# A change to a kernel

A Trainium2 kernel in raw Bass. Each change is traced through the code before it is run; then its result is given, and at the end why.

## The inputs

From the reference program:

~~~python
D_MODEL = 1024
BATCH = 1
SEQ = 256
DEPTH = 1
PLE_DIM = 256
D_FF = 2816
MLA_HEADS = 8
MLA_NOPE = 64
MLA_ROPE = 32
MLA_QK = MLA_NOPE + MLA_ROPE
MLA_V = 64
MLA_Q_RANK = 256
MLA_KV_RANK = 128
ROPE_THETA = 10000.0
DIFF_HEADS = 4
DIFF_QK = 64
DIFF_V = 2 * DIFF_QK
MIX_WIDTH = MLA_HEADS * MLA_V + DIFF_HEADS * DIFF_V
IN_SIZES = (MLA_Q_RANK, MLA_KV_RANK, MLA_ROPE,
            DIFF_HEADS * 2 * DIFF_QK, DIFF_HEADS * 2 * DIFF_QK, DIFF_HEADS * DIFF_V)
N_IN = sum(IN_SIZES)
IN_OFFSETS = [int(v) for v in np.cumsum(IN_SIZES)[:-1]]
Q_BLOCK = 128
EPS = 1e-6
DEPTH_2 = 2
N_EVEN = (DEPTH_2 + 1) // 2
N_ODD = DEPTH_2 // 2
HG_HEADS = 4
HG_DK = 128
HG_DV = 128
HG_WIDTH = HG_HEADS * HG_DK
HG_CHUNK = 32
CV_CH = D_MODEL - HG_HEADS * HG_DV
CV_K = 31
IN_COLS = 4 * HG_WIDTH + 2 * CV_CH
POOL_WINDOWS = (2, 4, 8, 16)
POOL_GROUPS = len(POOL_WINDOWS)
POOL_CH = D_MODEL // POOL_GROUPS
MEM_LEN = 256
XA_HEADS = 4
XA_DH = D_MODEL // XA_HEADS
LN_EPS = 1e-5
RMS_EPS = 1e-6
def setup_inputs(seed=0):
    out = dict(first_inputs(seed))
    for name, value in second_inputs(seed + 1).items():
        if name != "x":
            out[name + "_2"] = value
    return out
def setup_inputs(seed=0):
    import zlib
    import numpy as np
    out = dict(_drawn_inputs(seed))
    spreads = {}
    factors = {'g_ffn1': 5.415,
     'g_mix': 3.133,
     'g_q_lat': 8.0,
     'g_kv_lat': 8.0,
     'g_mla_q': 8.0,
     'g_mla_k': 8.0,
     'g_diff_q': 6.005,
     'g_diff_k': 6.309,
     'g_diff_sub': 5.774,
     'g_ffn2': 7.943,
     'g_ple_in': 8.0,
     'b_ple_gate': 8.0,
     'g_ple_out': 6.263,
     'lb_param_2': 6.795,
     'mem_ln_g_2': 8.0,
     'mem_ln_b_2': 5.492,
     'hg_norm_g_2': 8.0,
     'cv_b_2': 64.0,
     'cv_ln_g_2': 64.0,
     'cv_ln_b_2': 64.0,
     'pool_scale_2': 8.0}
    for name, (base, spread) in spreads.items():
        noise = np.random.default_rng([zlib.crc32(name.encode()), seed]).standard_normal(out[name].shape)
        drawn = base * np.exp(spread * noise) if base else spread * noise
        out[name] = __import__('jax').numpy.asarray(drawn.astype(out[name].dtype))
    for name, factor in factors.items():
        out[name] = (out[name] * factor).astype(out[name].dtype)
    return out
~~~

## The kernel

This version passes the check below. Parts that the changes do not touch are left out, as marked.

~~~python
import math
from contextlib import ExitStack
import numpy as np
import concourse.bass as bass
from concourse import mybir
F32 = mybir.dt.float32
F32R = mybir.dt.float32r
I32 = mybir.dt.int32
ALU = mybir.AluOpType
ACT = mybir.ActivationFunctionType
AX_X = mybir.AxisListType.X
P = 128
S = 256
D = 1024
DC = D // P
# ... lines 16 to 20 left out
HG_HEADS, HG_CHUNK = 4, 32
NCHUNK = S // HG_CHUNK
CV_CH, CV_K = 512, 31
CC = CV_CH // P
POOL_WINDOWS = (2, 4, 8, 16)
BAND = P + max(POOL_WINDOWS)
XA_HEADS = 4
ALPHA = 4 ** 0.25
LN_EPS, RMS_EPS = 1e-5, 1e-6
LAMBDA_INIT = 0.8 - 0.6 * math.exp(0.0)
SCALE_MLA = (NOPE + ROPE) ** -0.5
SCALE_DIFF = DIFF_QK ** -0.5
SCALE_XA = (D // XA_HEADS) ** -0.5
# ... lines 34 to 36 left out
BLK = TILES * P
RAW = 7
RING = 5
FFN_BLOCKS = 3 * FJ
AHEAD = 2
LATER = RAW - 4
WARM = 10
HALF = D // 2
# ... lines 45 to 56 left out
LAT = Q_RANK + KV_RANK + ROPE
# ... lines 58 to 60 left out
QK = NOPE + ROPE
OUT_K = ((0, 1), (2, 4), (5, 6), (7, 3))
AB_OUT = XA_OUT = ((0, 0), (0, 1), (1, 0), (0, 2), (0, 3), (1, 1), (1, 2), (1, 3))
LAYOUT = [("ffn1", FFN_BLOCKS), ("w_in", 12), ("kvup", 1), ("w_dv", 4), ("mem0a", 2), ("qup", 2), ("mem0c", 14),
          ("w_out", 8), ("ffn2", 4), ("ple_proj", 2), ("ffn2b", FFN_BLOCKS - 4), ("mem1a", 2), ("ple_gate", 8), ("ab_in", 20), ("ab_g", 4), ("mem1b", 4), ("ab_out", 8), ("mem1c", 2), ("xa_q0", 8), ("xa_o0", 8),
          ("ffn3", FFN_BLOCKS - AHEAD), ("mem1d", 2), ("pool", 2), ("mem1e", 6),
          ("xa_q1", 8), ("xa_o1", 8), ("ffn4", FFN_BLOCKS - AHEAD)]
FIRST = {}
COUNT = dict(LAYOUT)
NB = 0
# ... lines 71 to 77 stand in the diff
FIRST_CUT = (0, FIRST_W + HALF, FIRST_W + BLK + 2 * S, FIRST_W + BLK + 6 * S)
def first_x(c):
    return 8 + c * S + (0 if c < 2 else BLK)
def loads_of(b):
    return 16 * (b // RAW + (1 if b % RAW else 0))
# ... lines 83 to 127 left out
def pool_bands():
    t, parts = np.arange(P)[:, None], []
# ... lines 130 to 135 left out
def build(nc, x_d, first_d, mem_d, pT, prm_d, id_d, cst_d, late_d, row_d, w_d, out):
    with ExitStack() as ctx:
# ... lines 138 to 141 left out
        PB = [ctx.enter_context(nc.psum_tensor(f"bank{i}", [P, 512], F32)) for i in range(8)]
        w_raw = sb("w_raw", [P, RAW, BLK])
        w_hi = sb("w_hi", [P, RING, BLK], F32R)
        w_lo = sb("w_lo", [P, RING, BLK], F32R)
        xs = sb("xs", [P, DC, 2, S])
        x_hl = sb("x_hl", [P, DC, 2, S], F32R)
        x_hi, x_lo = x_hl[:, :, 0, :], x_hl[:, :, 1, :]
# ... lines 149 to 154 left out
        ident = sb("ident", [P, P])[:]
# ... lines 156 to 158 left out
        ones = sb("ones", [P, P])[:]
        rstd = sb("rstd", [P, S])
        rlat = sb("rlat", [P, 512])
        rv = sb("rv", [P, 512])
# ... lines 163 to 165 left out
        ARENA = 10368
# ... lines 167 to 184 left out
        hg_over, pool_over = scaled[:, 0:4], scaled[:, 4:12]
# ... lines 186 to 192 left out
        def flat(ap):
            return ap.rearrange("p a b -> p (a b)")
# ... lines 195 to 198 left out
        def region(at, *shape):
            n = 1
            for k in shape:
                n *= k
            v = arena[:, at:at + n]
            assert at + n <= ARENA
            if len(shape) == 2:
                v = v.rearrange("p (a b) -> p a b", b=shape[1])
            if len(shape) == 3:
                v = v.rearrange("p (a b c) -> p a b c", b=shape[1], c=shape[2])
            return v, at + n
        q_mla, at = region(0, 8, S)
        k_mla, at = region(at, 8, S)
        v_mla, at = region(at, 2, 512)
        dq, at = region(at, 4, S)
        dk, at = region(at, 4, S)
        dv, at = region(at, 2, 512)
        lat_n, s4 = region(at, 2, LAT)
        sq_b, _ = region(s4, 2, 512)
        lat_sqs, _ = region(s4, 2, LAT)
        sq_q, _ = region(ARENA - 8 * 2 * QK, 2, 2, 4 * QK)
        d_out, _ = region(at, 4, S)
# ... lines 221 to 233 left out
        xa_e, at = region(8 * S, 4, 2, S)
        xa_pt, at = region(at, 2, 2, S)
        ahead_raw, _ = region(at, AHEAD, BLK)
        ahead_hi = [flat(h_hi[:, 4 * k:4 * k + 4, :]) for k in range(AHEAD)]
        ahead_lo = [flat(h_lo[:, 4 * k:4 * k + 4, :]) for k in range(AHEAD)]
        sg, _ = region(0, 2, 512)
        hf, _ = region(2 * 512, 2, 512)
        diag, at = region(4 * 512, 2, P)
        p_raw, at = region(at, 2, S)
        pp, at = region(at, 8, S)
        pp_sq, at = region(at, 8, S)
        gate, at = region(at, 8, S)
        UB = S + CV_K - 1
        NG = HG_HEADS * NCHUNK
        ub, at = region(0, CC, UB)
        conv, at = region(at, CC, S)
        ag, at = region(at, CC, S)
        s0 = at
        logf, at = region(at, HG_HEADS, S)
        eb, _ = region(s0, HG_HEADS, S)
        sc, _ = region(s0, 2, 512)
# ... lines 255 to 261 stand in the diff
        hv, at = region(at, 2, 512)
# ... lines 263 to 271 stand in the diff
        xq = q_mla
        first, _ = region(18 * S, FIRST_CUT[-1])
        first_w = first[:, FIRST_W:FIRST_W + BLK]
        late, _ = region(28 * S, 4 * (BAND + P) + D)
        pool_gain = late[:, 4 * (BAND + P):]
# ... lines 277 to 280 left out
        def sems(names):
            return [sem(n) for n in names.split()]
        x_in = [sem(f"x_in{k}") for k in range(2)]
        first_in = [sem(f"first_in{k}") for k in range(3)]
        mem_in, p_in, prm_in, cst_in, out_done, ones_set = sems("mem_in p_in prm_in cst_in out_done ones_set")
        f_sg, f_h, f_t, f_hh, f_hl = sems("f_sg f_h f_t f_hh f_hl")
        xt_ready, xt_ps, ss_ready, rs_ready, dg_ready, rb_ps, rb_ready = sems(
            "xt_ready xt_ps ss_ready rs_ready dg_ready rb_ps rb_ready")
        raw_in = [sem(f"raw_in{k}") for k in range(RAW)]
        hi_ready, lo_ready, block_done, vec_chain = sems("hi_ready lo_ready block_done vec_chain")
        res_ready, xh_ready, xl_ready, y_ready, na_ready, nd_ready, xn_ready, xd_ready, over_alpha = sems(
            "res_ready xh_ready xl_ready y_ready na_ready nd_ready xn_ready xd_ready over_alpha")
        proj_sq, var_ready, lat_norm, lat_t, lat_hi, lat_lo, v_up, vup_evac, dv_evac = sems(
            "proj_sq var_ready lat_norm lat_t lat_hi lat_lo v_up vup_evac dv_evac")
        dq_sum, dq_n, dq_t, diff_evac, dk_n, dk_t = sems(
            "dq_sum dq_n dq_t diff_evac dk_n dk_t")
        f_gu, k_n, kr_n, k_t, k_evac, q_rot, q_t, q_up = sems("f_gu k_n kr_n k_t k_evac q_rot q_t q_up")
        mem_stat, mem_xn, mem_t, mem_g, mem_hi, mem_lo, mem_evac = sems("mem_stat mem_xn mem_t mem_g mem_hi mem_lo mem_evac")
        lam_prod, lam_ps, le_ready, bias_in, lb_ready = sems("lam_prod lam_ps le_ready bias_in lb_ready")
        s_ps, s_biased, s_max, s_exp, s_prob, t_ps, t_copy, o_ps = sems("s_ps s_biased s_max s_exp s_prob t_ps t_copy o_ps")
        mla_hi, mla_lo, do_sq, do_stat, do_rows, do_bc, do_n, do_hi, do_lo = sems(
            "mla_hi mla_lo do_sq do_stat do_rows do_bc do_n do_hi do_lo")
        pin_hi, pin_lo, pp_evac, pp_sqr, pp_sum, pp_stat, pp_var, gate_z, gate_sig = sems(
            "pin_hi pin_lo pp_evac pp_sqr pp_sum pp_stat pp_var gate_z gate_sig")
# ... lines 305 to 312 stand in the diff
        xq_evac, xo_hi, xo_lo, late_in, pool_w, pool_ps, pool_hi, pool_lo, zt_ps = sems(
            "xq_evac xo_hi xo_lo late_in pool_w pool_ps pool_hi pool_lo zt_ps")
        ahead_in, ahead_h, ahead_l = sems("ahead_in ahead_h ahead_l")
        row_in, y_set = sems("row_in y_set")
        LN = {v: k for k, v in enumerate((5, 6, 7, 8, 9, 10))}
        ROOTS = (("rms", 0), "mem", ("rms", 1), "lat", ("rms", 2), ("rms", 3), "ho", "conv",
                 *((v, t) for v in LN for t in range(2)))
        ROOT = {name: k + 1 for k, name in enumerate(ROOTS)}
        FFN3, FFN4 = FIRST["ffn3"] - AHEAD, FIRST["ffn4"] - AHEAD
# ... lines 322 to 357 left out
        def half(bank, k):
            return PB[bank][:, (k % 2) * S:(k % 2) * S + S]
# ... lines 360 to 393 left out
        def _(sp):
            for k in range(4):
                if k < 3:
                    cut = slice(*FIRST_CUT[k:k + 2])
                    sp.dma_start(first[:, cut], first_d[:, cut]).then_inc(first_in[k], 16)
# ... lines 399 to 404 stand in the diff
                if b == 7:
                    sp.dma_start(ident, id_d).then_inc(prm_in, 16)
                    sp.dma_start(prm[:], prm_d).then_inc(prm_in, 16)
                if b == 8:
                    sp.dma_start(mem_tok, mem_d).then_inc(mem_in, 16)
                if b == 12:
                    sp.dma_start(cst[:], cst_d).then_inc(cst_in, 16)
                if b - LATER in AHEAD_AT:
                    l, free = AHEAD_AT[b - LATER]
                    sp.wait_ge(block_done, free)
                    for k in range(AHEAD):
                        sp.dma_start(ahead_raw[:, k, :], w_d[NB + AHEAD * l + k]).then_inc(ahead_in, 16)
                if b - LATER in (FIRST["ffn3"] + 6, FIRST["ffn4"] + 6):
                    l = 0 if b < FIRST["ffn4"] else 1
                    sp.wait_ge(t_ps, NH + XA_HEADS * (l + 1))
                    sp.dma_start(ln_rows, row_d[l]).then_inc(row_in, 16)
                if b - LATER == FIRST["ffn3"] + 8:
                    sp.wait_ge(block_done, FIRST["xa_q0"])
                    sp.dma_start(late, late_d).then_inc(late_in, 16)
                if b - RAW in WHOLE:
                    sp.wait_ge(block_done, b - RAW + 1)
                elif b > RAW:
                    sp.wait_ge(lo_ready, split_of(b - RAW))
                sp.dma_start(w_raw[:, b % RAW, :], w_d[b]).then_inc(raw_in[b % RAW], 16)
            for t in range(2):
                for h in range(2):
                    if t and h:
                        sp.wait_ge(xd_ready, 4)
                    else:
                        sp.wait_ge(xn_ready, XN[10] + DC * t + 4 * h + 4)
                    c, s = slice(4 * h, 4 * h + 4), slice(t * P, (t + 1) * P)
                    sp.dma_start(out[:, c, s], xs[:, c, 0, s]).then_inc(out_done, 16)
            sp.wait_ge(out_done, 16 * 4)
        @block.gpsimd
        def _(pool):
            nc.gpsimd.memset(ones, 1.0).then_inc(ones_set, 1)
            nc.gpsimd.memset(minus_half, -0.5).then_inc(ones_set, 1)
            pool.wait_ge(ones_set, 2)
            def root(name, y, v):
                pool.wait_ge(var_ready, ROOT[name])
                nc.gpsimd.tensor_tensor(y, v, minus_half[:, 0:y.shape[1]], ALU.pow).then_inc(rooted, 1)
# ... lines 446 to 484 left out
        def _(act):
# ... lines 486 to 496 left out
            def blk():
                behind(nb[0])
                nb[0] += 1
                return nb[0] - 1
            def done(b):
                act.wait_ge(block_done, b + 1)
            def x_hi_of(v, lo=0, hi=DC):
                for c in range(lo, hi):
# ... lines 505 to 511 left out
                    nc.scalar.activation(x_hi[:, c, :], turned_x(v, c), ACT.Copy, scale=col(GAIN[v], c)).then_inc(xh_ready, 1)
            def x_square(v, h):
                for t in range(2):
                    if v:
                        act.wait_ge(xt_ready, XT[v] + 2 * h + t + 1)
                    k = 2 * h + t
                    nc.scalar.activation(x_part(h, t, 1), x_part(h, t), ACT.Square, accum_out=sq_sum[v][:, k:k + 1]).then_inc(ss_ready, 1)
            def embedding(k):
                done(FIRST["ple_proj"] + k // 2)
                w = slice(2 * k, 2 * k + 2)
                nc.scalar.activation(flat(pp[:, w, :]), PB[PP_BANK[k]][:, :], ACT.Copy).then_inc(pp_evac, 1)
                nc.scalar.activation(flat(pp_sq[:, w, :]), PB[PP_BANK[k]][:, :], ACT.Square).then_inc(pp_sqr, 1)
# ... lines 524 to 535 left out
            def memory_hi():
                for k in range(4):
                    w = slice(2 * k, 2 * k + 2)
                    act.wait_ge(mem_g, 2 * k + 2)
                    nc.scalar.activation(m_hi[:, w, :], mem_f[:, w, :], ACT.Copy).then_inc(mem_hi, 1)
# ... lines 541 to 546 left out
            def token_ffn(f, b0):
                b1 = b0 + (2 if f == 1 else 0)
                def sig(n):
                    w = FFN_W[n]
                    if n == 5:
                        act.wait_ge(f_gu, f + 1)
                    else:
                        done((b1 if n else b0) + ffn_place("G", n, 3))
                    if n:
                        act.wait_ge(f_h, 12 * f + 2 * n)
                    elif f < 2:
                        act.wait_ge(rooted, ROOT["rms", 2 * f])
                    for t in range(2):
                        if n == 5 and t:
                            done(b1 + ffn_place("G", n, 3))
                        scale = rs_tok[2 * f][:, t:t + 1] if f < 2 else 1.0
                        nc.scalar.activation(sg[:, t, 0:w], PB[t][:, 0:w], ACT.Silu, scale=scale).then_inc(f_sg, 1)
                def hidden_hi(n):
                    for k in range(FFN_LO[n]):
                        act.wait_ge(f_t, FFN_LO_ALL * f + 2 * n + k + 1)
# ... lines 567 to 579 stand in the diff
                    behind(FIRST["ple_proj"])
                    embedding(0)
                    embedding(1)
                    behind(FIRST["ple_proj"] + 1)
                for i in range(4):
# ... lines 585 to 625 left out
            def ln_x(v, t, lo=0, hi=DC):
                s = slice(t * P, (t + 1) * P)
                for c in range(lo, hi):
# ... lines 629 to 631 left out
                    for k, (a, b) in enumerate(XH_PART):
                        if v in (6, 9) and c == b - 1:
                            act.wait_ge(xn_ready, XN[v] + DC * t + b)
                            nc.scalar.activation(x_hi[:, a:b, s], xs[:, a:b, 0, s], ACT.Copy).then_inc(xh_ready, 1)
# ... lines 636 to 646 left out
            def mem_blocks(l, lo, hi):
                for m in range(lo, hi):
                    b = nb[0]
                    kind, k, i = fill(l, m)
                    if kind == "k":
                        done(b)
                        nc.scalar.activation(k_mem[l][:, k, :], k_bank(l, k)[:, 0:S], ACT.Copy).then_inc(mem_evac, 1)
                    elif i == 3:
                        done(b)
                        for t in range(2):
                            nc.scalar.activation(v_mem[l][:, t, k * HALF:(k + 1) * HALF], v_bank(l, k)[t][:, :], ACT.Copy, scale=1.0 / ALPHA
                                                 ).then_inc(mem_evac, 1)
                    blk()
            def exponentials(n, head):
# ... lines 661 to 666 left out
                else:
                    scale = SCALE_MLA if head[0] == "mla" else SCALE_XA
# ... lines 669 to 748 left out
            for k, (a, n) in enumerate(LAT_PARTS):
                for t in range(2):
                    nc.scalar.activation(lat_sqs[:, t, a:a + n], PB[4 + t][:, a:a + n], ACT.Square,
                                         accum_out=lat_ss[:, 2 * k + t:2 * k + t + 1]).then_inc(proj_sq, 1)
# ... lines 753 to 757 left out
            for k, (a, n) in enumerate(LAT_PARTS):
                for t in range(2):
                    nc.scalar.activation(lat_n[:, t, a:a + n], PB[4 + t][:, a:a + n], ACT.Copy,
                                         scale=lat_r[:, 2 * k + t:2 * k + t + 1]).then_inc(lat_norm, 1)
# ... lines 762 to 836 left out
            for c in range(2):
                nc.scalar.activation(h_hi[:, 6 + c, :], p_raw[:, c, :], ACT.Copy).then_inc(pin_hi, 1)
# ... lines 839 to 848 left out
            act.wait_ge(block_done, FREE[4])
            for c in range(DC):
                act.wait_ge(res_ready, c + 1)
                nc.scalar.activation(x_hi[:, c, :], xs[:, c, 0, :], ACT.Copy).then_inc(xh_ready, 1)
            ends = flat(bsum).rearrange("p (g s) -> p g s", s=HG_CHUNK)[:, :, HG_CHUNK - 1:HG_CHUNK]
            for n in range(20):
                b = FIRST["ab_in"] + n
                if n < 8 and n % 2:
                    done(b)
                    nc.scalar.activation(ag[:, n // 2, :], half(4 + n % 4, 0), ACT.Sigmoid).then_inc(ag_sig, 1)
                if n == 12:
                    act.wait_ge(f_ready, HG_HEADS)
                    nc.scalar.activation(logf[:, :, :], logf[:, :, :], ACT.Ln).then_inc(logf_ready, 1)
                blk()
                if 8 <= n < 12:
# ... lines 864 to 866 left out
                    nc.scalar.activation(hk[:, h, :], half(4 + n % 4, 0), ACT.Sigmoid, scale=-1.0).then_inc(f_sig, 1)
# ... lines 868 to 871 left out
                    nc.scalar.activation(hk[:, h, :], hk[:, h, :], ACT.Copy, scale=upper[:, h:h + 1]).then_inc(k_ready, 1)
                if 12 <= n < 16:
                    done(b)
                    nc.scalar.activation(hq[:, n - 12, :], half(4 + n % 4, 0), ACT.Copy).then_inc(q_evac, 1)
                if n in (17, 19):
                    c = (n - 16) // 2
                    done(b)
                    nc.scalar.activation(hv[:, :, c * S:(c + 1) * S],
                                         PB[4 + 2 * c][:, :].rearrange("p (t n) -> p t n", n=S), ACT.Copy).then_inc(v_copy, 1)
                if n == 14:
                    act.wait_ge(b_ready, 1)
                    nc.scalar.activation(eb[:, :, :], bsum[:, :, :], ACT.Exp).then_inc(e_ready, 1)
                    nc.scalar.activation(kt[:, :, :], bsum[:, :, :], ACT.Exp, scale=-1.0).then_inc(e_ready, 1)
                    nc.scalar.activation(decay.rearrange("p (g o) -> p g o", o=1), ends, ACT.Exp
                                         ).then_inc(e_ready, 1)
            act.wait_ge(sc_ps, 1)
# ... lines 888 to 913 stand in the diff
            mem_blocks(1, 4, 5)
            def conv_norm(c):
                act.wait_ge(conv_t, c // 2 + 1)
                nc.scalar.activation(conv[:, c, :], half(4 + c // 2, c), ACT.Silu, scale=col("cv_g", c),
# ... lines 918 to 925 stand in the diff
            for c in range(CC):
                act.wait_ge(conv_ln, c + 1)
                nc.scalar.activation(x_hi[:, 4 + c, :], conv[:, c, :], ACT.Copy, scale=1.0 / ALPHA).then_inc(cy_hi, 1)
            for n in range(6):
# ... lines 930 to 943 left out
            for c in range(DC):
# ... lines 945 to 947 left out
                nc.scalar.activation(x_hi[:, c, :], pooled(c), ACT.Copy, scale=pool_over[:, c:c + 1]).then_inc(pool_hi, 1)
# ... lines 949 to 967 left out
        def _(dve):
# ... lines 969 to 974 left out
            def mark(ins):
                ins.then_inc(vec_chain, 1)
                chain[0] += 1
            def settle():
                dve.wait_ge(vec_chain, chain[0])
# ... lines 980 to 986 left out
            def blk():
                behind(nb[0])
                nb[0] += 1
                return nb[0] - 1
            def done(b):
                dve.wait_ge(block_done, b + 1)
            def low(dst, src, hi, signal):
                nc.vector.tensor_tensor(dst, src, hi.bitcast(F32), ALU.subtract).then_inc(signal, 1)
            def low_gain(dst, src, g, hi, signal):
                nc.vector.scalar_tensor_tensor(dst, src, g, hi.bitcast(F32), ALU.mult, ALU.subtract).then_inc(signal, 1)
# ... lines 997 to 1081 left out
            def lower_bounds():
# ... lines 1083 to 1087 left out
                nc.vector.tensor_scalar(upper, lower, -1.0, 1.0, ALU.mult, ALU.add).then_inc(lb_ready, 1)
# ... lines 1089 to 1100 left out
            def parameters():
                dve.wait_ge(prm_in, 32)
# ... lines 1103 to 1114 left out
            def token_ffn(f, b0):
# ... lines 1116 to 1131 left out
                        times(hf[:, t, 0:S], PB[t][:, S:2 * S], t, sg[:, t, 0:S]).then_inc(f_h, 1)
                def hidden_lo(n):
                    for k in range(FFN_LO[n]):
                        dve.wait_ge(f_hh, FFN_LO_ALL * f + 2 * n + k + 1)
                        j = 2 * k + (4 if n == 5 else 0)
# ... lines 1137 to 1143 stand in the diff
                if f == 0:
                    parameters()
                if f == 1:
                    behind(FIRST["ple_proj"])
                    behind(FIRST["ple_proj"] + 1)
# ... lines 1149 to 1178 left out
                    hidden(n)
                    behind(b1 + ffn_place("U", n, 3))
                behind(b1 + 56)
                hidden_lo(4)
                behind(b1 + 57)
# ... lines 1184 to 1191 stand in the diff
                    x_update(v, 0)
                    behind(b1 + 62)
                    behind(b1 + 63)
                    x_lo_of(v, 0, 4)
                    behind(b1 + 64)
# ... lines 1197 to 1208 left out
            def residual_rows(f):
                dve.wait_ge(row_in, 16 * (f - 1))
                dve.wait_ge(xt_ps, 12 + 4 * LN[V_IN[f]] + 4)
                parts = [(x_part(h, t, 1), [quarters(ln_rows[:, k, h * HALF:(h + 1) * HALF]) for k in range(2)])
# ... lines 1213 to 1216 left out
                for x, (_, b) in parts:
                    nc.vector.tensor_tensor(x, x, b, ALU.add).then_inc(xt_ready, 1)
# ... lines 1219 to 1231 left out
            def ln_stats(v, t):
# ... lines 1233 to 1235 left out
                nc.vector.tensor_scalar(ln_var[:, t:t + 1], ln_mv[t][:, 1:2], eps, None, ALU.add).then_inc(var_ready, 1)
            def ln_norm(v, t):
                dve.wait_ge(rooted, ROOT[v, t])
# ... lines 1239 to 1253 left out
            def mem_blocks(lo, hi):
                for m in range(lo, hi):
                    blk()
            def softmax_in(n, head):
# ... lines 1258 to 1270 left out
                else:
                    scale = SCALE_MLA if head[0] == "mla" else SCALE_XA
# ... lines 1273 to 1303 left out
            def memory_attention(l):
                n0 = NH + XA_HEADS * l
                steps = {2: "a b a", 3: "b m0", 4: "p0 b m1", 5: "p1 b", 6: "b m2 p2", 7: "b l0 l1 m3 p3 b l2 b b l3 b b"}
                ahead = 0
# ... lines 1308 to 1502 left out
            def embed(c):
                dve.wait_ge(gate_sig, c + 1)
                link(nc.vector.tensor_tensor(gate[:, c, :], gate[:, c, :], pp[:, c, :], ALU.mult))
                nc.vector.tensor_tensor(xs[:, c, 0, :], turned_x(3, c), gate[:, c, :], ALU.add).then_inc(res_ready, 1)
            for c in range(DC):
# ... lines 1508 to 1510 left out
                nc.vector.tensor_tensor(gate[:, c, :], half(GATE_BANK[c], 0), rstd[:], ALU.mult).then_inc(gate_z, 1)
# ... lines 1512 to 1522 left out
            def conv_taps(n):
                for _ in range(min(n, CC * CV_K - sum(taps))):
                    c = [c for c in range(CC) if taps[c] < CV_K and sum(taps) >= comes[c]]
                    c = min(c, key=lambda i: (i == last[0], taps[i]))
                    k, last[0] = taps[c], c
                    src, w = ub[:, c, k:k + S], col("cv_w", c * CV_K + k)
                    if k == 0:
                        dve.wait_ge(u_ready, c + 1)
                        ins = nc.vector.tensor_scalar(conv[:, c, :], src, w, col("cv_b", c), ALU.mult, ALU.add)
                    else:
                        dve.wait_ge(vec_chain, made[c])
                        ins = nc.vector.scalar_tensor_tensor(conv[:, c, :], src, w, conv[:, c, :], ALU.mult, ALU.add)
                    if k < CV_K - 1:
                        mark(ins)
                        made[c] = chain[0]
                    else:
                        ins.then_inc(conv_done, 1)
                    taps[c] += 1
            def masked_scores():
                dve.wait_ge(sc_ps, 1)
                dve.wait_ge(hk_ready, 4)
                for t in range(2):
# ... lines 1545 to 1552 stand in the diff
                    nc.vector.tensor_tensor(ub[:, n // 2, CV_K - 1:], half(3 + n % 4, 0), ag[:, n // 2, :], ALU.mult
                                            ).then_inc(u_ready, 1)
                conv_taps(ahead[n])
                if n == 12:
                    dve.wait_ge(logf_ready, 1)
                    nc.vector.tensor_tensor_scan(flat(bsum), flat(go_on), flat(logf), 0.0, ALU.mult, ALU.add).then_inc(b_ready, 1)
                if n == 15:
                    dve.wait_ge(e_ready, 2)
                    dve.wait_ge(k_ready, HG_HEADS)
                    nc.vector.tensor_tensor(kt[:, :, :], kt[:, :, :], hk[:, :, :], ALU.mult).then_inc(hk_ready, 1)
                if n == 16:
                    dve.wait_ge(q_evac, HG_HEADS)
                    nc.vector.tensor_tensor(hq[:, :, :], hq[:, :, :], eb[:, :, :], ALU.mult).then_inc(hk_ready, 1)
                if n == 17:
                    dve.wait_ge(hk_ready, 1)
                    dve.wait_ge(e_ready, 3)
                    nc.vector.tensor_tensor(flat(hk).rearrange("p (g s) -> p g s", s=HG_CHUNK),
                                            flat(kt).rearrange("p (g s) -> p g s", s=HG_CHUNK),
                                            decay.rearrange("p (g o) -> p g o", o=1).broadcast_to([P, NG, HG_CHUNK]), ALU.mult
                                            ).then_inc(hk_ready, 1)
                if n == 0:
                    blk()
                if n != 1:
# ... lines 1576 to 1582 stand in the diff
                dve.wait_ge(e_ready, 3)
                dve.wait_ge(ds_ps, (NCHUNK - 1) * (h + 1))
                mark(nc.vector.tensor_copy(state_of(h, 1), PB[0][:, 0:P]))
                for n in range(1, NCHUNK - 1):
                    settle()
                    ins = nc.vector.scalar_tensor_tensor(state_of(h, n + 1), state_of(h, n),
                                                         decay[:, h * NCHUNK + n:h * NCHUNK + n + 1],
                                                         PB[n % 4][:, n // 4 * P:n // 4 * P + P], ALU.mult, ALU.add)
                    if n < NCHUNK - 2:
                        mark(ins)
# ... lines 1593 to 1604 stand in the diff
            settle()
            for t in range(2):
# ... lines 1607 to 1633 stand in the diff
                low_gain(x_lo[:, 4 + c, :], conv[:, c, :], 1.0 / ALPHA, x_hi[:, 4 + c, :], cy_lo)
            for n in range(5):
                blk()
            ln_first(5)
            ln_stats(5, 0)
# ... lines 1639 to 1670 left out
            for c in range(4, DC):
                nc.vector.tensor_scalar(xs[:, c, 0, P:S], turned_n(10, c, 1), col("ln_g", LN_COL[10] + c),
                                        col("ln_b", LN_COL[10] + c), ALU.mult, ALU.add).then_inc(xd_ready, 1)
        @block.tensor
        def _(pe):
            nb = [0]
            def blk():
                nb[0] += 1
                return nb[0] - 1
# ... lines 1680 to 1695 left out
            def whole_chunk(b, out, x, ready):
                pe.wait_ge(raw_in[b % RAW], loads_of(b))
                for k in range(TILES):
                    ready(k)
                    ins = nc.tensor.matmul(out, w_raw[:, b % RAW, k * P:(k + 1) * P], x[:, k, 0, :], start=k == 0, stop=k == TILES - 1)
                ins.then_inc(block_done, 1)
# ... lines 1702 to 1797 left out
            def token_rows(b, outs, chunks, w, hi, lo, start, stop=False, ready=None):
                arrived(b)
                for k, c in enumerate(chunks):
                    if ready:
                        ready(c)
                    for t in range(2):
                        s, o = slice(t * P, (t + 1) * P), slice(k * w, (k + 1) * w)
                        ins = three(outs[t][:, 0:w], hi[:, c, s], lo[:, c, s], w_hi[:, slot(b), o], w_lo[:, slot(b), o],
                                    start=start and k == 0, stop=stop and k == len(chunks) - 1)
                ins.then_inc(block_done, 1)
# ... lines 1808 to 1945 left out
            def mem_blocks(l, lo, hi):
                for m in range(lo, hi):
                    b = blk()
                    kind, n, i = fill(l, m)
                    if kind == "k":
                        if l == 0 or n >= 2:
                            pe.wait_ge(mem_evac, k_evacs(l, n))
                        if l == 0 and n == 7:
                            pe.wait_ge(s_max, 10)
                        chunk(b, k_bank(l, n)[:, 0:S], m_hi, m_lo)
                        continue
                    if i == 0 and (l or n):
                        pe.wait_ge(mem_evac, 20 if l else 2)
                        if l and n:
                            pe.wait_ge(na_ready, 2 * LN[8] + 2)
                            pe.wait_ge(nd_ready, 2 * LN[8] + 2)
                    arrived(b)
                    for k in range(2):
                        for t in range(2):
                            c, q, w = 2 * i + k, slice(t * P, (t + 1) * P), slice(k * HALF, (k + 1) * HALF)
                            ins = three(v_bank(l, n)[t][:, :], m_hi[:, c, q], m_lo[:, c, q], w_hi[:, slot(b), w], w_lo[:, slot(b), w],
                                        start=i == 0 and k == 0, stop=i == 3 and k == 1)
                    ins.then_inc(block_done, 1)
# ... lines 1969 to 2209 left out
            for c in range(DC):
# ... lines 2211 to 2217 left out
                if c == 1:
# ... lines 2219 to 2221 left out
                    nc.tensor.matmul(half(5, 1), ones, flat(diag), start=True, stop=True).then_inc(rb_ps, 1)
                elif c > 1:
                    chunk(b, half(GATE_BANK[c], 0), x_hi, x_lo)
            for n in range(20):
# ... lines 2226 to 2240 left out
                elif b in WHOLE:
                    whole_chunk(b, half(4 + n % 4, 0), xs, lambda k: pe.wait_ge(res_ready, k + 1))
# ... lines 2243 to 2245 left out
            for t in range(2):
                s = slice(t * P, (t + 1) * P)
                for h in range(HG_HEADS):
                    ins = nc.tensor.matmul(PB[t][:, h * P:(h + 1) * P], kt[:, h, s], hq[:, h, s], start=True, stop=True)
            ins.then_inc(sc_ps, 1)
            pe.wait_ge(hk_ready, 4)
            for t in range(2):
# ... lines 2253 to 2262 stand in the diff
                pe.wait_ge(kend_tr, 2)
                pe.wait_ge(sc_ready, 2)
                if h:
                    pe.wait_ge(st_ready, h)
                for n in range(NCHUNK - 1):
                    r, t = slice(n % 4 * HG_CHUNK, (n % 4 + 1) * HG_CHUNK), n // 4
                    nc.tensor.matmul(PB[n % 4][:, t * P:(t + 1) * P], kend_t[r, t, h * P:(h + 1) * P],
                                     hv[r, t, h * P:(h + 1) * P], start=True, stop=True).then_inc(ds_ps, 1)
# ... lines 2271 to 2311 stand in the diff
            for c in range(CC):
                for t in range(2):
                    ins = nc.tensor.transpose(half(4 + c // 2, c)[:, t * P:(t + 1) * P], xs[:, c, 1, t * P:(t + 1) * P], ident)
                if c % 2:
                    ins.then_inc(conv_t, 1)
            token_out(5, AB_OUT, "ab_out", lambda c: pe.wait_ge(hy_lo, c + 1) if c < 4 else pe.wait_ge(cy_lo, c - 3), lambda i: None)
# ... lines 2318 to 2326 left out
            for h in range(2):
                for k in range(2):
                    for c in (4 * h + k, 4 * h + k + 2):
                        nc.tensor.matmul(pooled(c)[:, 0:BAND], xs[:, c, 1, 0:P], band(c // 2, 0), start=True, stop=False,
                                         skip_group_check=True)
                        ins = nc.tensor.matmul(pooled(c)[:, P:S], xs[:, c, 1, P:S], band(c // 2, 1), start=False, stop=True,
                                               skip_group_check=True)
# ... lines 2334 to 2340 left out
            for t in range(2):
# ... lines 2342 to 2344 left out
                for g in range(4):
# ... lines 2346 to 2350 left out
                    if t and g % 2:
                        ins.then_inc(block_done, 1)
# ... lines 2353 to 2367 left out
def columns(w):
    k, n = w.shape[0] // P, w.shape[1] // P
    return w.reshape(k, P, n, P).transpose(2, 1, 0, 3).reshape(n, P, k * P)
# ... lines 2371 to 2373 left out
def token_blocks(w, width, per):
    k, n = w.shape[0] // (per * P), w.shape[1] // width
    return w.reshape(k, per, P, n, width).transpose(3, 0, 2, 1, 4).reshape(n, k, P, per * width)
# ... lines 2377 to 2395 left out
def weight_stream(x):
    parts = {}
# ... lines 2398 to 2401 left out
        parts[name] = token_ffn_blocks(g, u, d)
    parts["ffn2"], parts["ffn2b"] = parts["ffn2"][:4], parts["ffn2"][4:]
    w = x["w_in"][0]
    at = np.cumsum([0, Q_RANK, KV_RANK, ROPE, 512, 512, 512])
# ... lines 2406 to 2418 left out
    parts["mem0a"], parts["mem0c"] = mem[0][:2], mem[0][2:]
    at = 0
    for name in ("mem1a", "mem1b", "mem1c", "mem1d", "mem1e"):
        parts[name] = mem[1][at:at + COUNT[name]]
        at += COUNT[name]
    parts["w_out"] = out_blocks(x["w_out"][0], [(h, pair) for h in range(2) for pair in OUT_K])
    parts["ple_gate"] = columns(x["w_ple_gate"][0])
    parts["ple_proj"] = x["w_ple_proj"][0].reshape(2, P, 2, 4, P).transpose(2, 1, 3, 0, 4).reshape(2, P, BLK)
# ... lines 2427 to 2433 stand in the diff
        parts[f"xa_o{l}"] = out_blocks(x["xa_wo_2"][l], [(h, (2 * j, 2 * j + 1)) for h, j in XA_OUT])
    parts["pool"] = x["pool_w_2"][0].reshape(2, 2, 2, P, S).transpose(0, 3, 1, 2, 4).reshape(2, P, BLK)
    ahead = [parts[name][:AHEAD] for name in ("ffn3", "ffn4")]
    parts["ffn3"], parts["ffn4"] = parts["ffn3"][AHEAD:], parts["ffn4"][AHEAD:]
    return np.concatenate([parts[name] for name, count in LAYOUT] + ahead)
# ... lines 2439 to 2452 left out
        at = PRM["rope_" + name[-1]]
# ... lines 2454 to 2484 left out
~~~

## The check

Each version is built for the chip and then run in the instruction-level simulator with its race detector on. The run must end, and the outputs must be finite and agree with the reference within bounds. A version can fail by a data race, a semaphore race, a deadlock, NaN or inf, wrong values, a read of memory that it has not written, or a refusal by the build. The simulator fills memory that was never written with NaN and refuses most reads of bytes that still belong to an earlier tile. The race detector takes semaphore waits and drains, with what follows from them, as order. Queue order serves between TensorE's matmuls and transposes, except in the row-tile case below; on another engine it does not order a compute instruction's write after an earlier compute instruction's read, whatever the distance. It also counts as data races, when nothing orders them, two engines on one PSUM bank and 32-partition quadrant, reads included; two matmuls from different row tiles of one tiling mode into one bank and quadrant; and two Pool instructions in which different Q7 cores both read or both write the same 16 partitions, the cores being counted from each operand's start partition. A wait on an engine's compute instruction covers its earlier compute instructions. Most reads of SBUF or PSUM bytes last written under another tensor's name are refused, padding included.

## Change 1, to the kernel above

~~~diff
--- before.py
+++ after.py
@@ -71,7 +71,7 @@
 for _name, _count in LAYOUT:
     FIRST[_name] = NB
     NB += _count
-WHOLE = [FIRST["ab_in"] + n for n in (0, 1, *range(20, 24))]
+WHOLE = [FIRST["ab_in"] + n for n in (0, 1, *range(12, 16), *range(20, 24))]
 def parts_of(b):
     return b + 1 - sum(w <= b for w in WHOLE)
 FIRST_W = 8 + 2 * S
@@ -255,7 +255,7 @@
         s1 = at
         bsum, at = region(at, HG_HEADS, S)
         go_on = kv_mem[:, 3, 0:4 * S].rearrange("p (a b) -> p a b", b=S)
-        ho_sq_buf, _ = region(s1, HG_HEADS, S)
+        ho_sq_buf, _ = region(s1, 2, HALF)
         s2 = at
         hk, at = region(at, HG_HEADS, S)
         hq, at = region(at, HG_HEADS, S)
@@ -263,9 +263,9 @@
         s3 = at
         kt, at = region(at, HG_HEADS, S)
         kend_t, _ = region(s3, 2, 512)
-        hg, at = region(at, HG_HEADS, S)
-        ho_rc, ho_dg = rstd[:, 0:2 * HG_HEADS], region(s3, 2 * HG_HEADS, P)[0]
-        ho = ag
+        hg, at = region(at, 2, HALF)
+        ho_rc, ho_ss = rstd[:, 0:2 * HG_HEADS], rstd[:, 2 * HG_HEADS:4 * HG_HEADS]
+        ho = flat(ag).rearrange("p (t n) -> p t n", n=HALF)
         state = [xs[:, 4 * k:4 * k + 4, 1, :].rearrange("p c (n v) -> p c n v", v=P) for k in range(2)]
         def state_of(h, n):
             return state[h % 2][:, n // 2, n % 2, :]
@@ -305,8 +305,8 @@
         ag_sig, u_ready, f_sig, f_ready, k_ready, logf_ready, b_ready, q_evac, v_copy = sems(
             "ag_sig u_ready f_sig f_ready k_ready logf_ready b_ready q_evac v_copy")
         e_ready, hk_ready = sems("e_ready hk_ready")
-        sc_ps, sc_ready, kend_ps, kend_tr, ds_ps, st_ready, ho_ps, ho_sq, ho_sum, rooted, ho_da, ho_dd, ho_bc = sems(
-            "sc_ps sc_ready kend_ps kend_tr ds_ps st_ready ho_ps ho_sq ho_sum rooted ho_da ho_dd ho_bc")
+        sc_ps, sc_ready, kend_ps, kend_tr, ds_ps, st_ready, ho_ps, ho_sq, rooted, hy_t = sems(
+            "sc_ps sc_ready kend_ps kend_tr ds_ps st_ready ho_ps ho_sq rooted hy_t")
         g_silu, hy_f, hy_hi, hy_lo = sems("g_silu hy_f hy_hi hy_lo")
         conv_done, conv_ps, conv_stat, conv_na, conv_nd, conv_t, conv_ln, cy_hi, cy_lo = sems(
             "conv_done conv_ps conv_stat conv_na conv_nd conv_t conv_ln cy_hi cy_lo")
@@ -399,6 +399,8 @@
                 if k:
                     sp.dma_start(w_raw[:, k, :], w_d[k]).then_inc(raw_in[k], 16)
             for b in range(4, NB):
+                if b == 5:
+                    sp.wait_ge(first_in[2], 16)
                 if b in (5, 6):
                     h = b - 5
                     sp.dma_start(xs[:, 4 * h:4 * h + 4, 0, :], x_d[:, 4 * h:4 * h + 4, :]).then_inc(x_in[h], 16)
@@ -567,13 +569,15 @@
                         j = 2 * k + (4 if n == 5 else 0)
                         nc.scalar.activation(flat(h_hi[:, j:j + 2, :]), PB[2 + k][:, :], ACT.Copy).then_inc(f_hh, 1)
                 for i in range(AHEAD if f >= 2 else 0, 4):
+                    if f == 0 and i < 2:
+                        act.wait_ge(x_in[i], 16)
+                        x_square(0, i)
+                    if f == 0 and i == 3:
+                        act.wait_ge(prm_in, 32)
+                        sig(0)
                     behind(b0 + ffn_place("G", 0, i))
-                    if f == 0 and i in (1, 2):
-                        act.wait_ge(x_in[i - 1], 16)
-                        x_square(0, i - 1)
-                if f == 0:
-                    act.wait_ge(prm_in, 32)
-                sig(0)
+                if f:
+                    sig(0)
                 if f >= 2:
                     residual_in(f)
                 if f == 1:
@@ -888,26 +892,22 @@
             for t in range(2):
                 act.wait_ge(kend_ps, t + 1)
                 nc.scalar.activation(kend_t[:, t, :], PB[2 + t][:, :], ACT.Copy).then_inc(kend_tr, 1)
-            def gate_silu(h):
-                done(FIRST["ab_g"] + h)
-                nc.scalar.activation(hg[:, h, :], half(6 + h % 2, h // 2), ACT.Silu).then_inc(g_silu, 1)
-            gate_silu(0)
             for h in range(HG_HEADS):
-                if h < HG_HEADS - 1:
-                    gate_silu(h + 1)
-                else:
+                if h == HG_HEADS - 2:
+                    done(FIRST["ab_g"] + 3)
+                    for t in range(2):
+                        nc.scalar.activation(hg[:, t, :], PB[6 + t][:, :], ACT.Silu).then_inc(g_silu, 1)
+                if h == HG_HEADS - 1:
                     blk()
                     blk()
                     mem_blocks(1, 2, 3)
                 act.wait_ge(ho_ps, h + 1)
-                nc.scalar.activation(ho[:, h, :], half(4 + h % 2, 0), ACT.Copy)
-                nc.scalar.activation(ho_sq_buf[:, h, :], half(4 + h % 2, 0), ACT.Square).then_inc(ho_sq, 1)
+                for t in range(2):
+                    w, k = slice(h * P, (h + 1) * P), 2 * h + t
+                    nc.scalar.activation(ho_sq_buf[:, t, w], PB[4 + t][:, w], ACT.Square, accum_out=ho_ss[:, k:k + 1]).then_inc(ho_sq, 1)
                 if 0 < h < HG_HEADS - 1:
                     blk()
             mem_blocks(1, 3, 4)
-            act.wait_ge(rooted, ROOT["ho"])
-            for i in range(HG_HEADS):
-                nc.scalar.activation(ho_dg[:, i, :], ident, ACT.Copy, scale=ho_rc[:, i:i + 1]).then_inc(ho_da, 1)
             act.wait_ge(conv_stat, 1)
             nc.scalar.activation(x_part(0, 0, 1), quarters(PB[2][:, :]), ACT.Identity, scale=ln_r[:, 0:1], bias=ln_m[:, 0:1]
                                  ).then_inc(conv_na, 1)
@@ -918,8 +918,8 @@
                                      bias=col("cv_lnb", c)).then_inc(conv_ln, 1)
             act.wait_ge(block_done, FREE["hy"])
             for h in range(HG_HEADS):
-                act.wait_ge(hy_f, h + 1)
-                nc.scalar.activation(x_hi[:, h, :], ho[:, h, :], ACT.Copy).then_inc(hy_hi, 1)
+                act.wait_ge(hy_t, h + 1)
+                nc.scalar.activation(x_hi[:, h, :], half(1 - h // 2, h), ACT.Copy, scale=hg_over[:, h:h + 1]).then_inc(hy_hi, 1)
             mem_blocks(1, 5, 6)
             for c in range(CC):
                 conv_norm(c)
@@ -1137,7 +1137,7 @@
                         low(flat(h_lo[:, j:j + 2, :]), PB[2 + k][:, :], flat(h_hi[:, j:j + 2, :]), f_hl)
                 for i in range(AHEAD if f >= 2 else 0, 4):
                     behind(b0 + ffn_place("G", 0, i))
-                    if f == 0 and i == 2:
+                    if f == 0 and i == 0:
                         token_rstd(0)
                 if f >= 2:
                     residual_rows(f)
@@ -1184,8 +1184,8 @@
                 behind(b1 + 58)
                 last_hidden()
                 behind(b1 + 59)
+                hidden_lo(5)
                 behind(b1 + 60)
-                hidden_lo(5)
                 behind(b1 + 61)
                 if f < 2:
                     v = 2 * f + 1
@@ -1545,8 +1545,8 @@
                     nc.vector.copy_predicated(sc[:, t, :].rearrange("p (h q) -> p h q", q=P), bc(causal.bitcast(I32), HG_HEADS),
                                               PB[t][:, :].rearrange("p (h q) -> p h q", q=P)).then_inc(sc_ready, 1)
             dve.wait_ge(ones_set, 5)
-            ahead = (0, 0, 0, 2, 3, 2, 3, 2, 3, 0, 0, 0, 3, 0, 0, 0, 0, 0, 6, 5)
-            behind_lo = (0, 5, 2, 0, 3, 0, 3, 0, 0, 6, 4, 5, 0, 4, 4, 0, 0, 7, 0, 0)
+            ahead = (0, 0, 5, 1, 4, 1, 4, 0, 0, 0, 0, 23, 12, 0, 0, 11, 0, 0, 0, 20)
+            behind_lo = (0, 0, 2, 0, 3, 0, 3, 0, 0, 0, 0, 0, 0, 0, 0, 0, 0, 0, 0, 0)
             for n in range(20):
                 if n < 8 and n % 2:
                     dve.wait_ge(ag_sig, n // 2 + 1)
@@ -1576,7 +1576,7 @@
                     blk()
                 conv_taps(behind_lo[n])
             masked_scores()
-            conv_taps(9)
+            conv_taps(10)
             for h in range(HG_HEADS):
                 if h >= 2:
                     dve.wait_ge(ho_ps, h - 1)
@@ -1593,12 +1593,18 @@
                 ins.then_inc(st_ready, 1)
                 if h >= 2:
                     blk()
-                conv_taps((8, 8, 5, 14)[h])
-            dve.wait_ge(ho_sum, 1)
-            nc.vector.tensor_scalar(rv[:, 0:2 * HG_HEADS], PB[0][:, 0:2 * HG_HEADS], 1.0 / P, RMS_EPS, ALU.mult, ALU.add
-                                    ).then_inc(var_ready, 1)
+                conv_taps((6, 7, 3, 2)[h])
+            dve.wait_ge(ho_sq, 2 * HG_HEADS)
+            nc.vector.tensor_scalar(rv[:, 0:2 * HG_HEADS], ho_ss, 1.0 / P, RMS_EPS, ALU.mult, ALU.add).then_inc(var_ready, 1)
             conv_taps(CC * CV_K)
             blk()
+            dve.wait_ge(rooted, ROOT["ho"])
+            dve.wait_ge(g_silu, 2)
+            for h in range(HG_HEADS):
+                for t in range(2):
+                    w, k = slice(h * P, (h + 1) * P), 2 * h + t
+                    nc.vector.scalar_tensor_tensor(ho[:, t, w], PB[4 + t][:, w], ho_rc[:, k:k + 1], hg[:, t, w], ALU.mult, ALU.mult
+                                                   ).then_inc(hy_f, 1)
             dve.wait_ge(conv_ps, 1)
             for t in range(2):
                 mark(nc.vector.bn_stats(ln_bn[t][:, 0:6], PB[2 + t][:, :]))
@@ -1607,27 +1613,15 @@
                 mark(nc.vector.bn_aggr(ln_mv[t], ln_bn[t][:, 0:6]))
             settle()
             nc.vector.tensor_scalar(ln_var.rearrange("p (t o) -> p t o", o=1), ln_var_of, LN_EPS, None, ALU.add).then_inc(var_ready, 1)
-            dve.wait_ge(rooted, ROOT["ho"])
-            for i in range(HG_HEADS, 2 * HG_HEADS):
-                nc.vector.tensor_scalar(ho_dg[:, i, :], ident, ho_rc[:, i:i + 1], None, ALU.mult).then_inc(ho_dd, 1)
+            blk()
             dve.wait_ge(rooted, ROOT["conv"])
             nc.vector.tensor_scalar(ln_m[:, 0:1], ln_mv[0][:, 0:1], ln_r[:, 0:1], -1.0, ALU.mult, ALU.mult).then_inc(conv_stat, 1)
             nc.vector.tensor_scalar(x_part(0, 1, 1), quarters(PB[3][:, :]), ln_mv[1][:, 0:1], ln_r[:, 1:2], ALU.subtract, ALU.mult
                                     ).then_inc(conv_nd, 1)
-            dve.wait_ge(g_silu, HG_HEADS)
-            for h in range(HG_HEADS):
-                dve.wait_ge(ho_sq, h + 1)
-                mark(nc.vector.tensor_tensor(ho[:, h, :], ho[:, h, :], hg[:, h, :], ALU.mult))
-            blk()
-            mem_blocks(2, 3)
-            settle()
-            for h in range(HG_HEADS):
-                dve.wait_ge(ho_bc, h // 2 + 1)
-                nc.vector.scalar_tensor_tensor(ho[:, h, :], ho[:, h, :], hg_over[:, h:h + 1], half(1 - h // 2, h),
-                                               ALU.mult, ALU.mult).then_inc(hy_f, 1)
             for h in range(HG_HEADS):
                 dve.wait_ge(hy_hi, h + 1)
-                low(x_lo[:, h, :], ho[:, h, :], x_hi[:, h, :], hy_lo)
+                low_gain(x_lo[:, h, :], half(1 - h // 2, h), hg_over[:, h:h + 1], x_hi[:, h, :], hy_lo)
+            mem_blocks(2, 3)
             mem_blocks(3, 6)
             for c in range(CC):
                 dve.wait_ge(cy_hi, c + 1)
@@ -2253,10 +2247,18 @@
                 for h in range(HG_HEADS):
                     ins = nc.tensor.transpose(PB[2 + t][:, h * P:(h + 1) * P], hk[:, h, t * P:(t + 1) * P], ident)
                 ins.then_inc(kend_ps, 1)
-            def output_gate(h):
-                if h >= 2:
-                    pe.wait_ge(g_silu, h - 1)
-                whole_chunk(blk(), half(6 + h % 2, h // 2), xs, lambda k: None)
+            def output_gate(i):
+                b = blk()
+                if b not in WHOLE:
+                    token_rows(b, PB[6:8], (2 * i, 2 * i + 1), HALF, x_hi, x_lo, i == 0, i == 3)
+                    return
+                pe.wait_ge(raw_in[b % RAW], loads_of(b))
+                for k in range(2):
+                    for t in range(2):
+                        ins = nc.tensor.matmul(PB[6 + t][:, :], xs[:, 2 * i + k, 0, t * P:(t + 1) * P],
+                                               w_raw[:, b % RAW, k * HALF:(k + 1) * HALF], start=i == 0 and k == 0, stop=i == 3 and k == 1,
+                                               skip_group_check=True)
+                ins.then_inc(block_done, 1)
             pe.wait_ge(v_copy, 2)
             output_gate(0)
             for h in range(HG_HEADS):
@@ -2271,41 +2273,29 @@
                 if h < HG_HEADS - 1:
                     output_gate(h + 1)
                 else:
-                    pe.wait_ge(g_silu, h)
+                    pe.wait_ge(g_silu, 1)
                     mem_blocks(1, 2, 3)
                 pe.wait_ge(st_ready, h + 1)
-                if h >= 2:
-                    pe.wait_ge(ho_sq, h - 1)
-                o = PB[4 + h % 2]
+                w = slice(h * P, (h + 1) * P)
                 for t in range(2):
-                    nc.tensor.matmul(o[:, t * P:(t + 1) * P], hv[:, t, h * P:(h + 1) * P], sc[:, t, h * P:(h + 1) * P],
-                                     start=t == 0, stop=False, skip_group_check=True)
+                    nc.tensor.matmul(PB[4 + t][:, w], sc[:, t, w], hv[:, t, w], start=True, stop=False, skip_group_check=True)
                 for n in range(1, NCHUNK):
-                    s = slice(n * HG_CHUNK, (n + 1) * HG_CHUNK)
-                    ins = nc.tensor.matmul(o[:, s], state_of(h, n), hq[:, h, s], start=False, stop=True, skip_group_check=True)
+                    r, s = slice(n % 4 * HG_CHUNK, (n % 4 + 1) * HG_CHUNK), slice(n * HG_CHUNK, (n + 1) * HG_CHUNK)
+                    ins = nc.tensor.matmul(PB[4 + n // 4][r, w], hq[:, h, s], state_of(h, n), start=False, stop=True,
+                                           skip_group_check=True)
                 ins.then_inc(ho_ps, 1)
-            pe.wait_ge(g_silu, HG_HEADS)
-            mem_blocks(1, 3, 4)
-            for h in range(HG_HEADS):
-                pe.wait_ge(ho_sq, h + 1)
-                for t in range(2):
-                    ins = nc.tensor.matmul(PB[0][:, 2 * h + t:2 * h + t + 1], ho_sq_buf[:, h, t * P:(t + 1) * P], ones[:, 0:1],
-                                           start=True, stop=True)
-            ins.then_inc(ho_sum, 1)
-            mem_blocks(1, 4, 5)
+            pe.wait_ge(g_silu, 2)
+            mem_blocks(1, 3, 5)
             for c in range(CC):
                 pe.wait_ge(conv_done, c + 1)
                 for t in range(2):
                     ins = nc.tensor.transpose(PB[2 + t][:, c * P:(c + 1) * P], conv[:, c, t * P:(t + 1) * P], ident)
             ins.then_inc(conv_ps, 1)
-            pe.wait_ge(ho_da, HG_HEADS)
-            for i in range(2 * HG_HEADS):
-                if i == HG_HEADS:
-                    pe.wait_ge(ho_dd, HG_HEADS)
-                h = i // 2
-                ins = nc.tensor.matmul(half(1 - h // 2, h)[:, i % 2 * P:i % 2 * P + P], ones, ho_dg[:, i, :], start=True, stop=True)
-                if i % 4 == 3:
-                    ins.then_inc(ho_bc, 1)
+            for h in range(HG_HEADS):
+                pe.wait_ge(hy_f, 2 * h + 2)
+                for t in range(2):
+                    ins = nc.tensor.transpose(half(1 - h // 2, h)[:, t * P:(t + 1) * P], ho[:, t, h * P:(h + 1) * P], ident)
+                ins.then_inc(hy_t, 1)
             mem_blocks(1, 5, 6)
             pe.wait_ge(conv_na, 1)
             pe.wait_ge(conv_nd, 1)
@@ -2427,7 +2417,7 @@
     q, f, v, g, a, ag = np.split(x["ab_w_in_2"][0], 6, axis=1)
     gated = np.stack([columns(a), columns(ag)], 1).reshape(2 * CC, P, BLK)
     parts["ab_in"] = np.concatenate([gated, columns(np.concatenate([f, q], 1)), row_values(v)])
-    parts["ab_g"] = columns(g)
+    parts["ab_g"] = token_blocks(g, HALF, 2)[0]
     parts["ab_out"] = out_blocks(x["ab_w_out_2"][0], [(h, (2 * j, 2 * j + 1)) for h, j in AB_OUT])
     for l in range(2):
         parts[f"xa_q{l}"] = columns(x["xa_wq_2"][l])
~~~

### Trace

1. Hunks in order.
- `WHOLE` gains `ab_in` blocks 12..15.
- `ho_sq_buf`, `hg`, `ho` become token-major `[P, 2, 512]`; `ho_ss` is `rstd[:, 8:16]`; `ho_dg` goes.
- Semaphores `ho_sum`, `ho_da`, `ho_dd`, `ho_bc` go; `hy_t` arrives.
- SP waits `first_in[2]` at b = 5.
- ACT FFN 0: `x_square` and `sig(0)` move earlier.
- ACT mixer: one gate Silu per bank 6 and 7; Squares with `accum_out` read banks 4 and 5; the `x_hi` copy reads PSUM banks 1 and 0.
- DVE: `token_rstd(0)` and `hidden_lo(5)` move; tap counts change; `ho` comes from banks 4 and 5; `low_gain` reads banks 1 and 0.
- PE: token-major gate into banks 6 and 7; outputs into `PB[4 + t][:, w]`; transposes replace the broadcast matmuls.
- Host: `ab_g` becomes `token_blocks(g, HALF, 2)[0]`.

2. Blocks 12..15 on PE take `elif b in WHOLE: whole_chunk(b, half(4 + n % 4, 0), xs, ...)`. Operands are `xs[:, k, 0, :]`, all written once `res_ready` reaches 8. SP's reload uses `if b - RAW in WHOLE: sp.wait_ge(block_done, b - RAW + 1)`, so the raw slot is protected. The internals of `behind` and `slot` are left out; `parts_of` counts the longer `WHOLE`. Nothing printed breaks.

3. FFN 0. Is there a cycle? At i = 0 and 1, ACT waits `x_in[0]` and `x_in[1]`, which SP issues at b = 5 and 6, ahead of any ring wait since `b > RAW` starts at 8. The new `first_in[2]` wait is on a DMA already issued at k = 2. ACT's `prm_in` wait at i = 3 is met by the b = 7 loads. `sig(0)` needs `rooted`, fed by DVE's `token_rstd(0)` after its first `behind`; that needs the squares, which ACT issues by i = 1. No cycle shows in the printed lines. `hidden_lo(5)` moves one block earlier; the ACT placement of its high part is left out.

4. Tap counts. `ahead` sums to 5+1+4+1+4+23+12+11+20 = 81, `behind_lo` to 2+3+3 = 8, then 10, then 6+7+3+2 = 18: 117 of 4·31 = 124. `conv_taps(CC * CV_K)` takes the last 7. The first taps come at n = 2, after the `u_ready` write at n = 1. `comes` is left out. No tap is lost.

5. Gate layout. `token_blocks(g, 512, 2)[0]` gives 4 blocks, each with two K tiles of 512 columns. PE uses x chunks `2 * i + k` with columns `k * HALF`, `start` at i = 0, k = 0 and `stop` at i = 3, k = 1. Each bank gets 8 matmuls. The result is `[token, channel]`, matching `hg[:, t, :]`. All four blocks are in `WHOLE`, so the `token_rows` branch is unused.

6. Output arithmetic. The first matmul for (h, t) has stationary `sc[:, t, w]` (key by query) and moving `hv[:, t, w]`, so it gives query by value. The state term has stationary `hq[:, h, s]`, 32 columns, output `PB[4 + n // 4][r, w]`. For n = 1, r = 32:64 in bank 4; n = 4, r = 0:32 in bank 5; n = 7, r = 96:128 in bank 5. Contraction is 128 rows throughout, so there are no differing row tiles. Does head 1's `start=True` harm head 0? The Trainium skill's PSUM page says it clears the bits of the whole bank and leaves the data. Head 0's sum is already complete, and head 1's columns 128:256 get their bits set before the state terms. Values are right.

7. Who else touches banks 4 and 5? ACT, for each head:
`act.wait_ge(ho_ps, h + 1)` then `nc.scalar.activation(ho_sq_buf[:, t, w], PB[4 + t][:, w], ACT.Square, ...).then_inc(ho_sq, 1)`.
The old kernel put head h in bank `4 + h % 2` and PE waited `ho_sq, h - 1` before reusing it. Both the alternation and that wait are gone. Does anything else hold PE's head 1 matmuls behind ACT's head 0 Squares?

8. PE after the head 0 increment (`ho_ps` = 1), iteration h = 1:
- `kend_tr` ≥ 2 is from ACT, but before its head loop.
- `sc_ready` ≥ 2 and `st_ready` ≥ 1 are already met.
- Seven `ds_ps` matmuls go into banks 0..3.
- `output_gate(2)` waits only `raw_in`. Its load, of block `ab_g + 2`, was released by `block_done` of `ab_in + 15`, which is now whole.
- `pe.wait_ge(st_ready, 2)`.
Then PE writes `PB[4][:, 128:256]`.

9. Could `st_ready` 2 carry ACT's Squares? DVE at h = 1 skips the `h >= 2` wait, waits `e_ready` 3 (an old ACT value) and `ds_ps` 14, runs its own chain, then increments. `blk()` runs only for h ≥ 2, and after the increment. `conv_taps` waits `u_ready` and `vec_chain`, both DVE's. So no path leads from ACT's head 0 Squares to PE's head 1 write. ACT may be reading `PB[4][:, 0:128]` on all four quadrants while PE writes columns 128:256 of the same bank. The PSUM page's rule is to guard by bank and quadrant, not address; disjoint columns still collide. This is a data race.

10. Middle and last heads. At h = 2, DVE waits `ho_ps` ≥ 1, a PE event, so ACT is still absent. At h = 3 PE waits `g_silu` 1, which ACT increments after its head 1 Squares and before its head 2 Squares. Head 2's reads are therefore not covered by that wait; the waits inside the memory block could delay PE but are partly left out. The head 0/1 pair does not depend on them.

11. The tail, banks 1 and 0. PE increments `hy_t` per head, with heads 0 and 1 both in bank 1 (`half(1, 0)`, `half(1, 1)`). ACT reads head 0 after `hy_t` ≥ 1; PE's head 1 transposes wait only for `hy_f` ≥ 4, from DVE. That is a second unordered pair. After `hy_hi` = 1, DVE's `low_gain` reads `half(1, 0)` while ACT may read `half(1, 1)`; reads against reads count too.

12. Remaining items. DVE's `ho` product has one PSUM tensor input, legal. `ho_ss` is filled by eight accumulations, and DVE waits `ho_sq` ≥ 8 before reading. Column `2h + t` matches in `ho_ss`, `ho_rc` and the `hy_f` wait `2 * h + 2`. `hg` is complete at `g_silu` 2. Bounds and initialisation close.

13. Ranking: the bank 4/5 overlap between ACT's Square of head 0 and PE's head 1 output comes first, independent of left-out lines, because the `ho_sq` wait was dropped while all heads moved into shared banks. The bank 1/0 overlaps follow. No deadlock or wrong value was found. The forecast is a data race on a PSUM bank.

Verdict before the run: it fails with a data race (chance of passing: 4 in 100).

### Result

The version failed with a data race.

~~~text
PsumBankConflict: PSUM bank conflict (core 0): PE WRITE(bank4) and the earlier Activation READ(bank4) both use PSUM bank 4, partitions 0-31, and nothing orders them: the earlier instruction is Activation instruction #494 and engine PE is only synchronized with Activation instructions through #493.
Prior Instruction I-2083 : ACT Activation wait:S[ho_ps]>=1 out=[dt.float32@arena_set+4216:[[10368, 128], [1, 128]], dt.float32@rstd_set+8:[[256, 128], [1, 1]]] in=[dt.float32@bank4_set:[[512, 128], [1, 128]], 0, 1, 0] func=ActivationFunctionType.Square  update:S[ho_sq]++1
Current Instruction I-9316 :  PE Matmult wait:S[st_ready]>=2 out=[dt.float32@bank4_set+128:[[512, 128], [1, 128]]] in=[dt.float32@arena_set+7416:[[10368, 128], [1, 128]], dt.float32@arena_set+3320:[[10368, 128], [1, 128]]] start_tensor_calc=True stop_tensor_calc=False tile_size=(128, 128) tile_position=(0, 0) 
~~~

## Trying a fix

Steps 7 to 9 found it: Activation #494, head 0's Square on bank 4, has no order before PE I-9316 into `bank4_set+128`; PE knows Activation through #493. Step 11 names the same slip in banks 1 and 0. Likely, `token_out` also writes there, and its first wait, `hy_lo` 1, no longer covers every read.

~~~diff
--- before.py
+++ after.py
@@ -919,5 +919,5 @@
             act.wait_ge(block_done, FREE["hy"])
             for h in range(HG_HEADS):
-                act.wait_ge(hy_t, h + 1)
+                act.wait_ge(hy_t, h // 2 + 1)
                 nc.scalar.activation(x_hi[:, h, :], half(1 - h // 2, h), ACT.Copy, scale=hg_over[:, h:h + 1]).then_inc(hy_hi, 1)
             mem_blocks(1, 5, 6)
@@ -1620,5 +1620,5 @@
                                     ).then_inc(conv_nd, 1)
             for h in range(HG_HEADS):
-                dve.wait_ge(hy_hi, h + 1)
+                dve.wait_ge(hy_hi, 2 * (h // 2) + 2)
                 low_gain(x_lo[:, h, :], half(1 - h // 2, h), hg_over[:, h:h + 1], x_hi[:, h, :], hy_lo)
             mem_blocks(2, 3)
@@ -2277,4 +2277,6 @@
                     mem_blocks(1, 2, 3)
                 pe.wait_ge(st_ready, h + 1)
+                if h:
+                    pe.wait_ge(ho_sq, 2 * h)
                 w = slice(h * P, (h + 1) * P)
                 for t in range(2):
@@ -2296,5 +2298,6 @@
                 for t in range(2):
                     ins = nc.tensor.transpose(half(1 - h // 2, h)[:, t * P:(t + 1) * P], ho[:, t, h * P:(h + 1) * P], ident)
-                ins.then_inc(hy_t, 1)
+                if h % 2:
+                    ins.then_inc(hy_t, 1)
             mem_blocks(1, 5, 6)
             pe.wait_ge(conv_na, 1)
@@ -2305,5 +2308,5 @@
                 if c % 2:
                     ins.then_inc(conv_t, 1)
-            token_out(5, AB_OUT, "ab_out", lambda c: pe.wait_ge(hy_lo, c + 1) if c < 4 else pe.wait_ge(cy_lo, c - 3), lambda i: None)
+            token_out(5, AB_OUT, "ab_out", lambda c: pe.wait_ge(hy_lo, HG_HEADS) if c < 4 else pe.wait_ge(cy_lo, c - 3), lambda i: None)
             mem_blocks(1, 6, 7)
             ln_turn_halves(5)
~~~

Two Squares per head make `2 * h` cover every earlier head before PE writes banks 4 and 5. One `hy_t` per bank and `hy_hi` 2 or 4 hand banks 1 and 0 from PE to ACT to DVE, and `hy_lo` 4 closes their reads before `token_out`. No printed wait forms a cycle. The left-out `behind`, `FREE["hy"]` and the moved `mem_blocks(2, 3)` could still hide a second fault behind the first. Chance of passing: 77 in 100.

The patched version passed the check.

The run confirms that the patched version passes; it was not run on a chip. The patch cures the bank 4 and 5 fault, and the tail hunks, none run alone, close step 11's pairs in banks 1 and 0. That `token_out` writes those banks was a guess at left-out lines, so its `hy_lo` wait may be more order than needed. Given up is the overlap of one head's Squares with the next head's output, and of copy with transpose inside one bank.

## Why change 1 failed

The rule: two engines may not touch one PSUM bank and 32-partition quadrant unordered. It is in the message and on the PSUM page. Before the change, the heads alternated between banks 4 and 5 by `PB[4 + h % 2]`, and `pe.wait_ge(ho_sq, h - 1)` guarded the reuse from head 2 on.

A chip can be harmed: the PSUM page measured TensorE writes against ScalarE reads in one bank and quadrant, and lists `PSUM_COLLISION` with wrong data read. It needs overlap in time; how often that occurs here was not run.

The trace in hindsight. Steps 7 to 9 decided it, and they hold: the removed `ho_sq` wait, and the check that neither `ds_ps`, the gate block nor `st_ready` 2 carries ACT's head 0 Squares. The result names the same pair.

Step 12's "Bounds and initialisation close" is asserted there without a count. Steps 2 to 4 and 10 lean partly on left-out lines.

Step 11's second fault was not reached by the failing run. The patched version orders it: `hy_t` rises once per bank, after that bank's two heads are transposed, and DVE waits until ACT has copied both heads of the bank. It passed, but no run had the first repair without the second, so the message for step 11's pairs was never seen. That PE's head 1 transposes were unordered with ACT's head 0 copy also rests on the left-out value of `FREE["hy"]`, for which ACT waits just before its copies.

To carry over. When outputs that alternated between PSUM banks are re-laid so that all share the same banks, check that any two accesses by different engines to one bank and 32-partition quadrant are ordered, reads against reads included and even at disjoint columns, and that the waits kept really carry that order.
